# A change to a kernel

A Trainium2 kernel in Tile. Each change is traced through the code before it is run; then its result is given, and at the end why.

## The inputs

From the reference program:

~~~python
D_MODEL = 1024
BATCH = 1
SEQ = 256
DEPTH = 2
GRID_W = 64
CTX_LEN = 256
CONV_DIM = 512
CONV_WIDTH = 31
NA_HEADS = 8
NA_HEAD_DIM = 64
NA_DIM = NA_HEADS * NA_HEAD_DIM
NA_KH_MAX = 8
NA_KW = 16
C_HEADS = 16
C_KV_HEADS = 4
C_GROUP = C_HEADS // C_KV_HEADS
C_HEAD_DIM = 64
C_WINDOW = 128
C_BLOCK = 128
ROPE_BASE = 10000.0
N_GROUPS = 4
EXPERTS_PER_GROUP = 4
N_EXPERTS = N_GROUPS * EXPERTS_PER_GROUP
TOP_K = 2
D_EXPERT = 256
LN_EPS = 1e-5
NEG_INF = -1e30
kernel_name = 'hybrid_conv_natten_swa_hmoe_dit'
_drawn_inputs = setup_inputs
def setup_inputs(seed: int = 0) -> dict:
    key = jax.random.key(seed)
    ks = iter(jax.random.split(key, 32))
    f32 = jnp.float32
    n_even = (DEPTH + 1) // 2
    n_odd = DEPTH // 2
    beta = (8.0 * DEPTH) ** -0.25
    ab_cols = 2 * CONV_DIM + 3 * NA_DIM
    gqa_cols = (C_HEADS + 2 * C_KV_HEADS) * C_HEAD_DIM
    def nrm(shape, scale):
        return jax.random.normal(next(ks), shape, f32) * scale
    return {
        'x': nrm((BATCH, SEQ, D_MODEL), 1.0),
        'c': nrm((BATCH, D_MODEL), 1.0),
        'ctx': nrm((BATCH, CTX_LEN, D_MODEL), 1.0),
        'c_ctx': nrm((D_MODEL,), 1.0),
        'ada_w': nrm((DEPTH, D_MODEL, 6 * D_MODEL), 0.5 * D_MODEL ** -0.5),
        'ada_b': nrm((DEPTH, 6 * D_MODEL), 0.02),
        'ln_g': 1.0 + nrm((DEPTH, 2, D_MODEL), 0.02),
        'ln_b': nrm((DEPTH, 2, D_MODEL), 0.02),
        'ab_w_in': nrm((n_even, D_MODEL, ab_cols), D_MODEL ** -0.5),
        'ab_b_in': nrm((n_even, ab_cols), 0.02),
        'conv_w': nrm((n_even, CONV_WIDTH, CONV_DIM), CONV_WIDTH ** -0.5),
        'conv_b': nrm((n_even, CONV_DIM), 0.02),
        'conv_ln_g': 1.0 + nrm((n_even, CONV_DIM), 0.02),
        'conv_ln_b': nrm((n_even, CONV_DIM), 0.02),
        'na_rpb': nrm((n_even, NA_HEADS, 2 * NA_KH_MAX - 1, 2 * NA_KW - 1), 0.1),
        'ab_w_out': nrm((n_even, CONV_DIM + NA_DIM, D_MODEL), beta * (CONV_DIM + NA_DIM) ** -0.5),
        'ab_b_out': nrm((n_even, D_MODEL), 0.02),
        'gqa_w_in': nrm((n_odd, D_MODEL, gqa_cols), D_MODEL ** -0.5),
        'gqa_sink': nrm((n_odd, C_HEADS), 0.5),
        'gqa_w_out': nrm((n_odd, C_HEADS * C_HEAD_DIM, D_MODEL), beta * (C_HEADS * C_HEAD_DIM) ** -0.5),
        'router_group': nrm((DEPTH, D_MODEL, N_GROUPS), D_MODEL ** -0.5),
        'router_expert': nrm((DEPTH, D_MODEL, N_EXPERTS), D_MODEL ** -0.5),
        'exp_w_gate': nrm((DEPTH, N_EXPERTS, D_MODEL, D_EXPERT), D_MODEL ** -0.5),
        'exp_w_up': nrm((DEPTH, N_EXPERTS, D_MODEL, D_EXPERT), D_MODEL ** -0.5),
        'exp_w_down': nrm((DEPTH, N_EXPERTS, D_EXPERT, D_MODEL), beta * D_EXPERT ** -0.5),
    }
def setup_inputs(seed=0):
    import zlib
    import numpy as np
    out = dict(_drawn_inputs(seed))
    spreads = {}
    factors = {'ctx': 5.114,
     'ada_b': 6.403,
     'ab_b_in': 8.0,
     'conv_b': 8.0,
     'conv_ln_g': 52.905,
     'conv_ln_b': 51.701,
     'na_rpb': 64.0,
     'ab_b_out': 8.0,
     'gqa_sink': 64.0}
    for name, (base, spread) in spreads.items():
        noise = np.random.default_rng([zlib.crc32(name.encode()), seed]).standard_normal(out[name].shape)
        drawn = base * np.exp(spread * noise) if base else spread * noise
        out[name] = jnp.asarray(drawn.astype(out[name].dtype))
    for name, factor in factors.items():
        out[name] = (out[name] * factor).astype(out[name].dtype)
    return out
~~~

## The kernel

This version passes the check below. Parts that the changes do not touch are left out, as marked.

~~~python
from contextlib import ExitStack, contextmanager
from itertools import chain
import numpy as np
import concourse.bass as bass
import concourse.bacc as bacc
import concourse.tile as tile
from concourse import mybir
from concourse.bass_utils import run_bass_kernel_spmd
F32 = mybir.dt.float32
F32R = mybir.dt.float32r
BF = mybir.dt.bfloat16
I32 = mybir.dt.int32
AF = mybir.ActivationFunctionType
OP = mybir.AluOpType
# ... lines 15 to 40 left out
TAIL0 = 2
# ... lines 42 to 59 left out
    after = {}
# ... lines 61 to 102 left out
def plan1():
# ... lines 104 to 110 left out
    at = {}
    for x, c in ORDER1:
        at[x, c] = n
# ... lines 114 to 124 left out
    for u, e in enumerate(map(experts, UNITS)):
# ... lines 126 to 130 left out
        for f in range(2):
            lo = ("DVE", .6) if u == N - 1 else ("POOL", 1.25)
# ... lines 133 to 169 left out
    at = {}
    for x, c in ORDER0:
        at[x, c] = n
# ... lines 173 to 217 left out
class Kern:
    def __init__(self, ctx, tc, d, out):
        self.tc, self.nc, self.d, self.out = tc, tc.nc, d, out
        self.C = ctx.enter_context(tc.tile_pool(name="consts", bufs=1))
# ... lines 222 to 230 left out
        self.tiles = {}
        self.issued = 0
        self.after = {}
# ... lines 234 to 237 left out
        self.wq = []
        self.limit = 1 << 30
        self.W = None
# ... lines 241 to 250 left out
        self.W = old
# ... lines 252 to 292 left out
    def take(self, i=None):
        t, self.held = self.tiles.pop(min(self.tiles) if i is None else i)
        return t
    def release(self, held=None):
        held = held or self.held
        if self.lent or held[0] is self.raw:
            self.free.append(held)
        self.pump()
    def part(self, name):
        self.turn[name] ^= 1
        return self.wsp.tile([128, 2048], F32R, name=f"{name}{self.turn[name]}")
    def split(self, pool=False, n=1, bufs=None, low=False):
        w = self.take()
        h, l = bufs or (self.part("wh"), self.part("wl"))
        for i in range(n):
            s = slice(i * 2048 // n, (i + 1) * 2048 // n)
            if pool:
                self.nc.gpsimd.tensor_scalar(h[:, s], w[:, s], 1.0, 0.0, op0=OP.mult, op1=OP.add)
            else:
                self.nc.scalar.copy(h[:, s], w[:, s])
            (self.nc.gpsimd if pool or low else self.nc.vector).tensor_tensor(l[:, s], w[:, s], h[:, s].bitcast(F32), op=OP.subtract)
        self.release()
        return h, l
    def split_steps(self, n):
        w, held = self.take(), self.held
# ... lines 318 to 336 left out
    def pv(self):
        return self.ps.tile([128, 512], F32, name="pv", bufs=1)
    def aux(self):
        return self.ps.tile([128, 512], F32, name="aux", bufs=1)
# ... lines 341 to 344 left out
    def rowload(self, pool, name, src, n, bufs=1):
# ... lines 346 to 348 left out
    def load_consts(self):
# ... lines 350 to 358 left out
        self.ident = self.cb[:, C_ID:C_ID + 128]
# ... lines 360 to 366 left out
        self.rout = P.tile([128, 2, 8, 32], F32, name="rout")
# ... lines 368 to 431 left out
    def row_mod(self, p, g, j0, c, h):
        r = 32 * (j0 + h) + c
        self.nc.tensor.matmul(p, self.ident[:, r:r + 1].to_broadcast([128, 128]), self.adar[g], start=True, stop=True)
# ... lines 435 to 452 left out
    def table(self, f):
        self.nc.scalar.activation(self.C.tile([128, 1], F32, name="tab"), self.ident[:, 0:1], f)
    def transposes(self, src, k0, p=None):
        p = self.tp() if p is None else p
        for k in range(4):
            self.nc.tensor.transpose(p[:, k * 128:(k + 1) * 128], src[:, (k0 + k) * 128:(k0 + k + 1) * 128], self.ident)
        return p
    def hl_from(self, h, l, src, bias=None):
        if bias is None:
            self.nc.scalar.copy(h, src)
            self.nc.vector.tensor_tensor(l, src, h.bitcast(F32), op=OP.subtract)
        else:
            self.nc.scalar.activation(h, src, AF.Identity, bias=bias)
            self.nc.vector.scalar_tensor_tensor(l, src, bias, h.bitcast(F32), op0=OP.add, op1=OP.subtract)
    def inproj0(self, M, bo):
        nc, d, W = self.nc, self.d, self.W
# ... lines 469 to 485 left out
        w, held = self.take(), self.held
        nxt = self.part("wh"), self.part("wl")
        def cut(i):
            s = slice(i * 512, i * 512 + 512)
            nc.scalar.copy(nxt[0][:, s], w[:, s])
            nc.gpsimd.tensor_tensor(nxt[1][:, s], w[:, s], nxt[0][:, s].bitcast(F32), op=OP.subtract)
        lo = None
        for kt in range(8):
# ... lines 494 to 499 left out
            nc.scalar.copy(uh[:, kt], u)
            if lo:
                lo()
            lo = lambda kt=kt, u=u: nc.vector.tensor_tensor(ul[:, kt], u, uh[:, kt].bitcast(F32), op=OP.subtract)
        lo()
        self.release(held)
# ... lines 506 to 509 left out
        def conv(i):
# ... lines 511 to 516 left out
            for t in range(31):
                self.bgq.append(lambda t=t: tap(t))
# ... lines 519 to 533 left out
        parts = [nxt, self.split()]
        for c in range(8):
# ... lines 536 to 541 left out
            if c == 0:
# ... lines 543 to 546 left out
                nc.scalar.dma_start(self.rout, d["rout"])
# ... lines 548 to 552 left out
            parts.append(self.split())
            self.bg(TAPS_IN[c])
        pv = [self.mm() for _ in range(4)]
        for half in range(2):
            w = parts[8 + half]
            for t in range(4):
                for k in range(4):
                    kt = half * 4 + k
                    sl, ts = slice(k * 512, k * 512 + 512), slice(t * 128, t * 128 + 128)
                    self.mm3(pv[t], (uh[:, kt, ts], ul[:, kt, ts]), (w[0][:, sl], w[1][:, sl]), kt == 0, kt == 7)
            self.ada(ADA_IN[8 + half])
            self.bg(TAPS_IN[8 + half])
        for t in range(4):
            nc.scalar.copy(v[:, t, :], pv[t])
        return qT, kT, v, acc
    def attend(self, jobs, scores, vap, out, pa=None, sinks=None, hook=None):
        nc, W = self.nc, self.W
        S, P, T, R = {}, {}, {}, {}
# ... lines 571 to 573 left out
        def exps(i):
# ... lines 575 to 580 left out
            P[i] = pa[i % 4] if pa else W.tile([128, 512], F32, name="pexp", bufs=5)
# ... lines 582 to 591 left out
        def flip(i):
# ... lines 593 to 595 left out
            for k in range(nk // 128):
                nc.tensor.transpose(t[:, k * 128:(k + 1) * 128], p[:, k * 128:(k + 1) * 128], self.ident)
            T[i] = W.tile([128, 512], F32, name="pT", bufs=4)
            nc.scalar.copy(T[i][:, :nk], t[:, :nk])
        def pv(j):
            nk = jobs[j][2]
            po = self.pv()
            for k in range(nk // 128):
                for s in range(2):
                    nc.tensor.matmul(po[64 * s:64 * s + 64, :128], vap(jobs[j + s], k),
                                     T[j + s][:, k * 128:(k + 1) * 128], start=(k == 0),
                                     stop=(k == nk // 128 - 1), skip_group_check=True)
            del T[j], T[j + 1]
            return lambda: out(jobs[j], po)
        for i in range(n + 5):
# ... lines 611 to 621 left out
            if i % 2 and 0 <= i - 5 < n:
                done = pv(i - 5)
# ... lines 624 to 627 left out
    def attn0(self, M, bo, qT, kT, v, acc):
        nc, d, W = self.nc, self.d, self.W
# ... lines 630 to 634 left out
        def load_rp():
            hp = len(rp)
            rp.append(ra[:, hp % 2])
# ... lines 638 to 665 left out
        def hook(i):
            if i in WO_AT0:
                wo.append(self.split_steps(8))
# ... lines 669 to 675 left out
            if i > 32:
                banks.append(self.mm())
                nc.scalar.copy(banks[-1], bo[:, 0:512])
# ... lines 679 to 683 left out
        def cstats(t):
            p = self.tp()
            for i in range(4):
                nc.tensor.transpose(p[:, i * 128:(i + 1) * 128], acc[:, i, t // 2, t % 2 * 128:t % 2 * 128 + 128],
                                    self.ident)
# ... lines 689 to 691 left out
            nc.scalar.copy(cn[t], p)
            nc.vector.bn_stats(cst[:, t], p)
            nc.vector.bn_aggr(cmv[:, t], cst[:, t])
        def conv_ln():
# ... lines 696 to 704 left out
            for i in range(4):
                p = self.tp()
                for t in range(4):
                    nc.tensor.transpose(p[:, t * 128:(t + 1) * 128], cn[t][:, i * 128:(i + 1) * 128], self.ident)
# ... lines 709 to 712 left out
        for t in range(4):
            self.bgq.append(lambda t=t: cstats(t))
# ... lines 715 to 718 left out
    def outproj(self, l, cath, catl, tiles, order, base, hook=None, bias=None, banks=None):
        nc, T = self.nc, len(tiles)
        st, ends = {}, {}
        def bank(h):
            p = self.mm()
            if bias is not None:
                nc.scalar.copy(p, bias[:, h * 512:h * 512 + 512])
# ... lines 726 to 759 left out
        for n, g in enumerate(order[:2]):
            w = self.wq.pop(0)
# ... lines 762 to 768 left out
            if n == 0:
                self.wq.append(self.split())
                self.wq.append(self.split(bufs=[self.area(i, [2048], F32R) for i in ((0, 1) if l else (0, 2))], low=l == 0))
        name = {x: f"{x}{i}" for x, i in self.turn.items()}
        if l == 0:
            *steps, td, lg = self.tokens(tiles)
        else:
            self.lend_parts(len(self.stream), *(f"{x}{i ^ 1}" for x, i in self.turn.items()))
# ... lines 777 to 779 left out
        w = self.wq
        self.wq = []
# ... lines 782 to 814 left out
        if l:
            assert self.issued == self.at1[LENT1]
            self.free.append((self.hl, "H1", self.issued + 1))
# ... lines 818 to 823 left out
        parts = [*name.values(), *(f"{x}{i}" for x, i in self.turn.items())]
# ... lines 825 to 844 left out
    def logits(self, p, w, x):
        for kt in range(8):
            j = 32 * (kt % 4)
            self.nc.tensor.matmul(p[j:j + 32, :x(kt).shape[1]], w[:, kt], x(kt), start=(kt < 4), stop=(kt > 3),
                                  skip_group_check=True)
    def four(self, p):
        return p[:, 128:256].rearrange("p (j n) -> p n j", j=4)[:, 0:20]
    def tokens1(self):
        nc, W, P = self.nc, self.W, self.nc.gpsimd
        gb = self.affine(1)
        lg = self.C.tile([128, 2, 20], F32, name="lg")
        R = W.tile([128, 512], F32, name="pexp", bufs=5)
        R, self.lgt = R[:, :256].rearrange("p (k n) -> p k n", k=8), R[:, 256:].rearrange("p (t n) -> p t n", t=2)
        nc.vector.tensor_tensor(R, self.rout[:, 1], gb[:, 0, :, 1:2].to_broadcast([128, 8, 32]), op=OP.mult)
        td = [[], []]
        q = self.pv()
        self.logits(q, self.rout[:, 1], lambda kt: gb[:, 1, kt, 1:2])
# ... lines 862 to 868 left out
        def token(E, t, h):
            n = self.nt(2 + t)
            s = slice(h * 512, h * 512 + 512)
            x[t, h] = self.C.tile([128, 512], F32, name=("rope", "ada4")[h]) if t else W.tile([128, 512], F32, name="pexp", bufs=5)
# ... lines 873 to 879 left out
        def whole(t):
            nc.vector.tensor_scalar(lT[t], q[t][:, :128], cv, None, op0=OP.add)
            nc.tensor.transpose(q[t][:, 128:256], lT[t], self.ident)
# ... lines 883 to 885 left out
        def high(t, h):
            s = slice(h * 512, h * 512 + 512)
            nc.scalar.copy(td[0][t][:, s], x[t, h])
        def low(t, h):
            s = slice(h * 512, h * 512 + 512)
            nc.vector.tensor_tensor(td[1][t][:, s], x[t, h], td[0][t][:, s].bitcast(F32), op=OP.subtract)
        def first():
            p = turn(0)
            for h in range(2):
                nc.scalar.copy(x[0][h], p[h])
            for h in range(2):
                list(token(P, 0, h))
            q.append(self.pv())
            logits(0)
            self.m5p = [self.row_mod(self.mm(), 4, 2, 1, h) for h in range(2)]
        def second():
# ... lines 902 to 909 left out
            for h in range(2):
                nc.scalar.copy(x[1][h], p[h])
# ... lines 912 to 916 left out
            q.append(self.aux())
# ... lines 918 to 927 left out
        return first, second, td, lg
    def rows_1(self):
        nc, P = self.nc, self.nc.gpsimd
        self.gb1 = self.area(4, [2, 1024])
        for i, name in enumerate(("ln_g", "ln_b")):
# ... lines 933 to 935 left out
        for h in range(2):
            s = slice(h * 512, h * 512 + 512)
            x = self.W.tile([128, 512], F32, name="pexp", bufs=5)
# ... lines 939 to 942 left out
    def tokens(self, tiles):
        nc, C = self.nc, self.C
# ... lines 945 to 947 left out
        tT = self.part("wh").bitcast(F32).rearrange("p (a k n) -> p a k n", a=2, k=8)
        td = self.dram.tile([T * 128, 1024], F32, name="td")
        tr = self.part("wl").bitcast(F32).rearrange("p (a n) -> p a n", a=2)
# ... lines 951 to 964 left out
        def back(t):
            x = tT[:, t % 2]
            p = self.pv()
            self.logits(p, self.rout[:, l], lambda kt: x[:, kt])
            yield
            lT = self.W.tile([128, 512], F32, name="pT", bufs=4)[:, :128]
            nc.scalar.copy(lT, p[:, :128])
            q = [self.mm(), self.mm()]
            for h in range(2):
                for k in range(4):
                    nc.tensor.transpose(q[h][:, k * 128:(k + 1) * 128], x[:, 4 * h + k], self.ident)
                if h == 0:
                    nc.tensor.transpose(p[:, 128:256], lT, self.ident)
            tt = tr[:, t % 2]
            def copies():
                nc.scalar.copy(tt[:, 0:512], q[0])
                (nc.scalar.copy if t > 1 else nc.vector.tensor_copy)(tt[:, 512:1024], q[1])
# ... lines 982 to 1019 left out
    def front(self, lg, O, M, T):
        nc, V, tl = self.nc, self.nc.vector, self.small
        pr = self.pv()
        nc.tensor.matmul(pr[:, :T * 16], self.tri, M.rearrange("p t e -> p (t e)"), start=True, stop=False,
                         skip_group_check=True)
        for t in range(T - 1):
            n = T - 1 - t
            nc.tensor.matmul(pr[:, (t + 1) * 16:T * 16].rearrange("p (t e) -> p t e", e=16), self.ones,
                             M[:, t:t + 1, :].to_broadcast([128, n, 16]), start=False, stop=(t == T - 2),
                             skip_group_check=True)
        for t in range(T):
            nc.tensor.matmul(pr[:, 128:144], self.ones, M[:, t], start=(t == 0), stop=(t == T - 1),
                             skip_group_check=True)
        R = pr[:, :T * 16].rearrange("p (t e) -> p t e", e=16)
        def weights():
# ... lines 1035 to 1038 left out
            V.tensor_tensor(dg, g4, gm[:, :, None].to_broadcast([128, T, 4]), op=OP.subtract)
# ... lines 1040 to 1044 left out
            V.tensor_tensor(ew, el[:, 1], el[:, 0], op=OP.subtract)
# ... lines 1046 to 1049 left out
            wt = tl("wt", [2, T])
            V.scalar_tensor_tensor(wt[:, 0], ew, 1.0, gp, op0=OP.add, op1=OP.mult)
            V.reciprocal(wt[:, 0], wt[:, 0])
            V.tensor_tensor(wt[:, 1], wt[:, 0], ew, op=OP.mult)
            yield wt
        weights = weights()
        return R, pr[:, 128:144], lambda: next(weights)
    def rank_key(self, pcnt, R, M, T, tl, key0):
# ... lines 1058 to 1066 left out
        V.tensor_tensor(c2, by(key, 0), by(key, 1), op=OP.is_gt)
        V.reduce_sum(posn, c2, axis=AX.X)
        V.tensor_tensor(c2, by(posn, 0), by(e16, 1), op=OP.is_equal)
        V.tensor_tensor(c2, c2, by(e16, 0), op=OP.mult)
        V.reduce_sum(perm, c2, axis=AX.X)
        V.tensor_copy(pi, perm)
        def room(tab):
# ... lines 1074 to 1079 left out
            V.tensor_tensor(left, cnt, left, op=OP.subtract)
# ... lines 1081 to 1089 left out
    def route(self, lg):
        nc, W, C, V = self.nc, self.W, self.C, self.nc.vector
# ... lines 1092 to 1100 left out
        rt = dict(idx=idx, dst=dst, O=O, cs=tl("cs", [E]))
# ... lines 1102 to 1105 left out
        def make(s, mask, n):
            for k in range(2):
                nc.scalar.mul(B[:, k, 0, :, :n], mask[:, k], cb[:, C_PID:C_PID + 1])
                V.tensor_tensor(B[:, k, 1, :, :n], mask[:, k], tau[:, :, None].to_broadcast([128, T, n]), op=OP.mult)
                nc.scalar.copy(B[:, k, 3, :, :n], mask[:, k])
                if k:
                    nc.scalar.copy(B[:, k, 2, :, :n], mask[:, k])
# ... lines 1113 to 1128 left out
        def late():
# ... lines 1130 to 1157 left out
            rt["wt"] = weights()
# ... lines 1159 to 1177 left out
    def gate_up(self, p, x, w, k):
        n = len(w)
        for kt in (2 * k, 2 * k + 1):
            for j, w_j in enumerate(w):
                r = slice(128 // n * j, 128 // n * (j + 1))
                self.nc.tensor.matmul(p[r], x(kt)[:, r], w_j[:, kt % 4 * 512:kt % 4 * 512 + 512], start=(kt == 0),
                                      stop=(kt == 7), skip_group_check=True)
    def h_t(self, h, p):
        for k in range(2):
            self.nc.tensor.transpose(p[:, k * 128:(k + 1) * 128], h[:, k * 128:(k + 1) * 128], self.ident)
        yield
        hT = self.W.tile([128, 2, 128], F32, name="hT", bufs=2)
        self.nc.scalar.copy(hT, p[:, :256].rearrange("p (k s) -> p k s", k=2))
        yield hT
    def down(self, p, hT, w, f):
        n = len(w)
        for k in range(2):
            o = k * 1024 + f * 512
            for j, w_j in enumerate(w):
                s = slice(128 // n * j, 128 // n * (j + 1))
                self.nc.tensor.matmul(p[s], hT[:, k, s], w_j[:, o:o + 512], start=(k == 0), stop=(k == 1),
                                      skip_group_check=True)
    def moe(self, td, rt, m5base, m5rows, consts):
        nc, W, V = self.nc, self.W, self.nc.vector
        S, N = 512, len(UNITS0)
# ... lines 1203 to 1206 left out
        def chunks(d, u, c):
            e = UNITS0[u]
            for x in experts(e):
                if (x, c) not in d:
                    d[x, c] = self.take(self.at0[x, c]), self.held
            w = [d[x, c][0] for x in e]
            def give():
                for x in experts(e):
                    if last(x)(u):
                        self.release(d.pop((x, c))[1])
# ... lines 1217 to 1223 left out
        def tr(u, h):
# ... lines 1225 to 1228 left out
            (V.tensor_copy if h else nc.scalar.copy)(X[u][:, 4 * h:4 * h + 4], p)
            yield
        def mm(u, k):
            if k == 0:
                P[u] = self.pv() if u % 2 else self.aux()
# ... lines 1234 to 1245 left out
            for x in self.h_t(hs.pop(u), self.mm()):
                hT[u] = x
                yield
        def rows(u):
            ys[u] = m5rows(rt["cs"][:, u:u + 1], self.last[u][0] if u in self.last else None)
            yield
        def down(u, f):
            w, give = chunks(dw, u, 2)
            p = self.mm()
            self.down(p, hT[u], w, f)
            if f:
                give()
            yield
            if u == N - 1:
                end.append(p)
                if f == 0:
# ... lines 1262 to 1271 stand in the diff
                V.tensor_tensor(ys[u][:, s], p, ys[u][:, s], op=OP.mult)
            yield
        def scatter(u):
            self.scatter(yd, ys.pop(u), rt["dst"][:, u:u + 1], S, st)
            yield
        def turn(u):
            (b, held), o = self.borrow(), W.tile([128, 2, 4, 128], F32, name="rgb")
            self.last[u] = b[:, :1024], b[:, 1024:1536], held
            slot, mask = rt["last"]
            w = self.C.tile([128, 2, 4], F32, name="wlast")
            V.tensor_tensor(w, rt["wt"], mask[:, :, :, u], op=OP.mult)
            for k in range(2):
                for t in range(4):
                    i = V.tensor_scalar(o[:, k, t], self.cb[:, C_IOTA:C_IOTA + 128], slot[:, k, t:t + 1], w[:, k, t:t + 1],
# ... lines 1286 to 1291 stand in the diff
                self.limit = self.end0
                self.pump()
            yield
            p = self.mm()
            for t in range(4):
                for k in range(2):
                    nc.tensor.matmul(p[:, t * 128:t * 128 + 128], o[:, k, t], self.ident, start=(k == 0), stop=(k == 1),
                                     skip_group_check=True)
            yield
            nc.scalar.copy(self.last[u][1], p)
            yield
        def loads(t):
            self.join_load(yd, t)
            if t in (1, 3):
                self.limit = self.end0 + (2 if t > 1 else 1)
                self.pump()
# ... lines 1308 to 1330 left out
    def scatter(self, yd, y, dst, S, st=None):
        i = self.nc.gpsimd.indirect_dma_start(out=yd[:, :], out_offset=bass.IndirectOffsetOnAxis(ap=dst, axis=0),
                                              in_=y, in_offset=None, bounds_check=2 * S - 1, oob_is_err=False)
        if st is not None:
            for o in st:
                self.tc.declare_no_dep(i.ins, o.ins, reason="rows of other tokens")
            st.append(i)
    def overflow(self, T, S, td, rt, m5rows):
        nc, tc, W, V = self.nc, self.tc, self.W, self.nc.vector
        some = nc.values_load(rt["xi"][0:1, 16:17], min_val=0, max_val=16 * T)
        with tc.If(some > 0):
            for e in range(16):
                n = nc.values_load(rt["xi"][0:1, e:e + 1], min_val=0, max_val=T)
                with tc.If(n > 0):
                    ws = [r[0].tile([128, 2048], F32, name=r[1]) for r in self.free[:3]]
                    for i, w in enumerate(ws):
# ... lines 1347 to 1349 left out
                    wt = W.tile([128, 2, T], F32, name="ovw")
                    V.tensor_tensor(wt, rt["wt"], rt["O"][:, :, :, e], op=OP.mult)
                    V.tensor_tensor(wt[:, 0], wt[:, 0], wt[:, 1], op=OP.add)
                    with tc.For_i(0, n, 1):
                        V.tensor_scalar(ov, ov, -128.0, None, op0=OP.add)
                        p = self.pv()
# ... lines 1356 to 1364 left out
                        for h in range(2):
                            nc.scalar.copy(x[:, 4 * h:4 * h + 4], self.transposes(xg, 4 * h).rearrange("p (k s) -> p k s", k=4))
                        V.tensor_scalar(f[:, 0], f[:, 0], 256.0, None, op0=OP.is_ge)
                        p = self.aux()
# ... lines 1369 to 1373 left out
                        *_, hT = self.h_t(sl, self.pv())
# ... lines 1375 to 1382 left out
                        for t in range(T):
                            V.tensor_scalar(c[:, 0, t], self.cb[:, C_IOTA:C_IOTA + 128], ov[:, t:t + 1], wt[:, 0, t:t + 1],
                                            op0=OP.is_equal, op1=OP.mult)
                            nc.tensor.transpose(p[:, t * 128:t * 128 + 128], c[:, 0, t], self.ident)
                        nc.scalar.copy(c[:, 1], p.rearrange("p (t n) -> p t n", t=T))
# ... lines 1388 to 1394 left out
        W, V = self.W, self.nc.vector
# ... lines 1396 to 1403 left out
    def route1(self, lg, m5):
        nc, W, V = self.nc, self.W, self.nc.vector
# ... lines 1406 to 1410 left out
        for h in range(2):
            nc.scalar.copy(m5[:, h * 512:h * 512 + 512], self.m5p[h])
        tw = tl("tw", [T, 16, 2])
        nc.gpsimd.tensor_copy(tw[:, :, :, 0], cb[:, C_TOK:C_TOK + 2][:, :, None].to_broadcast([128, T, 16]))
        def onehot(a, b):
            G = self.C.tile([128, T, 256], F32R, name="rout")
# ... lines 1417 to 1457 left out
        V.tensor_tensor(pg, pos.rearrange("p k t -> p (k t)")[:, :, None].to_broadcast([128, 2 * T, 4]),
                        cb[:, C_G4:C_G4 + 4][:, None].to_broadcast([128, 2 * T, 4]), op=OP.subtract)
        def slots(g):
            return onehot(*([pg[:, k * T + t, g:g + 1] for t in range(T)] for k in range(2)))
        wt = weights()
        V.tensor_tensor(tmp[:, 0], is_p, wt[:, :, :, None].to_broadcast([128, 2, T, 16]), op=OP.mult)
        V.tensor_tensor(tw[:, :, :, 1], tmp[:, 0, 0], tmp[:, 0, 1], op=OP.add)
        tb = tl("tb", [len(UNITS), 2])
        rt = dict(slots=slots, O=O, tok=tb[:, :, 0], w=tb[:, :, 1], wt=wt)
        def table(G, u):
            p = self.tp()
            n, o = len(UNITS[u]), 128 * (u % 2)
            for j, e in enumerate(UNITS[u]):
                r = slice(128 // n * j, 128 // n * (j + 1))
                for t in range(T):
                    nc.tensor.matmul(p[r, 0:2], G[:, t, o + r.start:o + r.stop].bitcast(F32), tw[:, t, e], start=(t == 0),
                                     stop=(t == T - 1), skip_group_check=True)
            return p
        def copy(p, u):
            V.tensor_copy(tb[:, u], p[:, 0:2])
        def rest():
            rt["Rs"], rt["xi"] = room(cb[:, C_TAB + 16:C_TAB + 32])
        rt.update(table=table, copy=copy, rest=rest)
# ... lines 1481 to 1487 left out
    def moe1(self, td, route, m5):
        nc, W, V = self.nc, self.W, self.nc.vector
        iota = self.cb[:, C_IOTA + 1:C_IOTA + 257]
        acc = [[self.mm() for f in range(2)] for t in range(2)]
        X = [self.hl.tile([128, 8, 256], F32, name="H0")]
        N = len(UNITS)
        G = {0: next(route)}
        def rows(g, kt):
            n = min(256, 128 * (N - 2 * g))
            p = self.fetch(td, G[g], kt, n)
            if (g, kt) == (1, 0):
                X.append(self.hl.tile([128, 8, 256], F32, name="H1"))
            yield
            (nc.vector.tensor_copy if kt % 2 and g else nc.scalar.copy)(X[g % 2][:, kt, :n], p)
# ... lines 1502 to 1505 left out
        rt = next(route)
        self.table(AF.Silu)
        P, gu, hs, hT, dw, Cs, ys, gb = {}, {}, {}, {}, {}, {}, {}, []
        def mm(u, k):
            e = experts(UNITS[u])
            if k == 0:
                P[u] = self.aux()
            if k % 2 == 0:
                gu[u] = {x: (self.take(self.at1[x, k // 2]), self.held) for x in e}
            o = 128 * (u % 2)
            self.gate_up(P[u], lambda kt: X[u // 2 % 2][:, kt, o:o + 128], [gu[u][x][0] for x in UNITS[u]], k)
            if k % 2:
                for _, held in gu.pop(u).values():
                    self.release(held)
            yield
        def act(u):
            sl = W.tile([128, 256], F32, name="sl", bufs=2)
            nc.scalar.activation(sl, P[u][:, 0:256], AF.Silu)
            if u == N - 1:
                assert self.issued == len(self.stream)
                r = self.free.pop(0)
                gb.append(r[0].tile([128, 2, 1024], F32, name=r[1]))
                for i, name in enumerate(("ln_g", "ln_b")):
# ... lines 1529 to 1535 left out
        def h_t(u):
            for x in self.h_t(hs.pop(u), self.pv()):
# ... lines 1538 to 1540 left out
            Cs[u] = W.tile([128, 256], F32R, name="C", bufs=2)
            V.tensor_scalar(Cs[u], iota, rt["tok"][:, u:u + 1], None, op0=OP.is_equal)
            yield
        def down(u, f):
            if f == 0:
                dw[u] = {x: (self.take(self.at1[x, 2]), self.held) for x in experts(UNITS[u])}
            p = self.aux() if (u, f) == (N - 1, 1) else self.pv()
            self.down(p, hT[u], [dw[u][x][0] for x in UNITS[u]], f)
            if f:
                for _, held in dw.pop(u).values():
                    self.release(held)
# ... lines 1552 to 1556 left out
            hi = W.tile([128, 512], F32R, name="yh", bufs=2)
            nc.scalar.copy(hi, y)
            yield
            lo = W.tile([128, 512], F32R, name="yl", bufs=2)
            (V if u == N - 1 else nc.gpsimd).tensor_tensor(lo, y, hi.bitcast(F32), op=OP.subtract)
            ys[u, f] = hi, lo
            yield
        def comb(u, f):
            for i, y in enumerate(ys[u, f]):
                for t in range(2):
                    nc.tensor.matmul(acc[t][f], Cs[u][:, t * 128:t * 128 + 128], y, start=False,
                                     stop=(u == N - 1 and i == 1), skip_group_check=True)
            del ys[u, f]
            yield
# ... lines 1571 to 1573 left out
        def table(u):
            p = rt["table"](G[u // 2], u)
            yield
            rt["copy"](p, u)
# ... lines 1578 to 1591 left out
        kinds = dict(mm=mm, act=act, hT=h_t, C=onehot, down=down, comb=comb, slots=slots, table=table, rows=rows, rest=rest,
# ... lines 1593 to 1601 left out
    def overflow1(self, td, rt, m5, acc, end):
        nc, tc, W, V = self.nc, self.tc, self.W, self.nc.vector
        T = 2
        iota = self.cb[:, C_IOTA:C_IOTA + 256]
        some = nc.values_load(rt["xi"][0:1, 16:17], min_val=0, max_val=32)
        with tc.If(some > 0):
            for e in range(16):
                n = nc.values_load(rt["xi"][0:1, e:e + 1], min_val=0, max_val=2)
                with tc.If(n > 0):
                    ws = [r[0].tile([128, 2048], F32, name=r[1]) for r in self.free[:3]]
                    for i, w in enumerate(ws):
# ... lines 1613 to 1618 left out
                    V.tensor_tensor(we[:, :, 1], rt["O"][:, 0, :, e], rt["wt"][:, 0], op=OP.mult)
                    V.tensor_tensor(wk, rt["O"][:, 1, :, e], rt["wt"][:, 1], op=OP.mult)
                    V.tensor_tensor(we[:, :, 1], we[:, :, 1], wk, op=OP.add)
                    with tc.For_i(0, n, 1):
                        V.tensor_scalar(ov, ov, -128.0, None, op0=OP.add)
                        G = self.C.tile([128, T, 256], F32R, name="rout")
                        for t in range(T):
                            V.tensor_scalar(G[:, t, :128], iota[:, :128], ov[:, t:t + 1], None, op0=OP.is_equal)
                        X = self.hl.tile([128, 8, 256], F32, name="H0")
                        for kt in range(8):
                            (nc.scalar.copy if kt % 2 else V.tensor_copy)(X[:, kt, :128], self.fetch(td, G, kt, 128))
                        tb = self.pv()
# ... lines 1631 to 1634 left out
                        p = self.aux()
# ... lines 1636 to 1641 left out
                        *_, h = self.h_t(sl, self.pv())
                        C = W.tile([128, 256], F32R, name="C", bufs=2).bitcast(F32)
                        V.tensor_scalar(C, self.cb[:, C_IOTA + 1:C_IOTA + 257], tw[:, 0:1], None, op0=OP.is_equal)
                        for f in range(2):
# ... lines 1646 to 1651 left out
                            for t in range(T):
                                nc.tensor.matmul(acc[t][f], C[:, t * 128:t * 128 + 128], y, start=False, stop=True,
                                                 skip_group_check=True)
            end()
    def resid(self, l, tiles):
        nc = self.nc
        x = {}
        def load(h):
            x[h] = self.W.tile([128, 2, 512], F32, name="rgb")
            for i, name in enumerate(("ln_g", "ln_b")):
                a = self.d[name][l, 0, h * 512:h * 512 + 512]
                (nc.scalar if h else nc.gpsimd).dma_start(x[h][:, i], bass.AP(tensor=a.tensor, offset=a.offset, ap=[[0, 128], [1, 512]]))
        def step(h, row, first):
            if first:
# ... lines 1666 to 1670 left out
        for h in range(2):
            o += [lambda h=h, i=i, row=r: step(h, row, i == 0) for i, (_, r, _) in enumerate(tiles)]
            if h == 0:
                o.append(lambda: load(1))
        return o
    def join_load(self, yd, t):
        if t == 0:
            self.zs = {}
        self.zs[t] = z, _ = self.borrow()
        v = yd.rearrange("(k s) n -> s k n", k=2)
        for k in range(2):
            self.nc.sync.dma_start(z[:, k * 1024:(k + 1) * 1024], v[t * 128:(t + 1) * 128, k])
    def join_first(self, t, wt, pool):
        n, z, w = self.nt(t), self.zs[t][0][:, 0:1024], wt[:, 0, t:t + 1]
        if pool:
            self.nc.gpsimd.tensor_scalar(z, z, w, 0.0, op0=OP.mult, op1=OP.add)
            self.nc.gpsimd.tensor_tensor(n, n, z, op=OP.add)
        else:
            self.nc.vector.scalar_tensor_tensor(n, z, w, n, op0=OP.mult, op1=OP.add)
# ... lines 1690 to 1701 stand in the diff
        snk = self.rowload(C, "snk", self.d["sink"], 16)
        yield
        sng = C.tile([128, 16], F32, name="sng")
        nc.vector.tensor_scalar(sng, snk, -1.0, None, op0=OP.mult)
        mk = [C.tile([128, 128], BF, name=f"mk{i}") for i in range(2)]
        idb = C.tile([128, 128], BF, name="idb")
        nc.vector.tensor_copy(idb, self.ident)
        for i, o in enumerate((C_MA, C_MB)):
            nc.vector.tensor_copy(mk[i], self.cb[:, o:o + 128])
        self.sink = snk, sng, mk, idb
        yield
    def affine1(self):
        nc = self.nc
        self.gbu = gb = self.C.tile([128, 2, 8, 2], F32, name="gbt")
        for i in range(2):
            v = self.lnc[:, 0, 1, i]
            nc.vector.tensor_tensor(gb[:, i], self.mods[1][:, 1], v[:, :, None].to_broadcast([128, 8, 2]), op=OP.mult)
        nc.vector.tensor_tensor(gb[:, 1], gb[:, 1], self.mods[1][:, 0], op=OP.add)
    def u1(self, wt):
        nc, W = self.nc, self.W
# ... lines 1722 to 1737 left out
        def half(t, h):
            c, ts = t // 2, slice(t * 128, t * 128 + 128)
            p = self.transposes(self.nt(t), 4 * h)
            f = W.tile([128, 512], F32, name="pT", bufs=4).rearrange("p (k n) -> p k n", k=4)
            for k in range(4):
                kt = 4 * h + k
                q, a, b = p[:, k * 128:(k + 1) * 128], gb[:, 0, kt, c:c + 1], gb[:, 1, kt, c:c + 1]
                if t == 3 and h:
                    nc.vector.tensor_scalar(f[:, k], q, a, b, op0=OP.mult, op1=OP.add)
                else:
                    nc.scalar.activation(f[:, k], q, AF.Identity, bias=b, scale=a)
            yield
            hi = self.uh[h][:, :, ts]
            if t > 1:
                nc.gpsimd.tensor_scalar(hi, f, 1.0, 0.0, op0=OP.mult, op1=OP.add)
            else:
                nc.scalar.copy(hi, f)
            yield
            nc.vector.tensor_tensor(self.ul[h][:, :, ts], f, hi.bitcast(F32), op=OP.subtract)
# ... lines 1757 to 1774 stand in the diff
            next(a)
            if t < 3:
                rs = sums(t + 1)
            next(a)
            if t < 3:
# ... lines 1780 to 1791 stand in the diff
                next(b)
            if t:
                yield t - 1
        for *_, held in self.last.values():
            self.release(held)
        yield 3
        for held in self.held1:
            self.release(held)
    def inproj1(self, u1):
        nc, W, d = self.nc, self.W, self.d
        cos, sin = self.rope[:, 0], self.rope[:, 1]
        rpm = self.cb[:, C_RPM:C_RPM + 128]
        lat = slice(256, 512)
        v = self.area(4, [4, 256])
        def rope(dst, src, t2=None):
# ... lines 1807 to 1814 left out
        w = self.wq.pop(0)
        for t in u1:
# ... lines 1817 to 1823 left out
            nc.scalar.copy(v[:, t, :], p[:, :256])
# ... lines 1825 to 1831 left out
        def k_finish(i, s):
            r = W.tile([128, 512], F32, name="pT", bufs=4)[:, :256]
            list(rope(r, s[:, 256:512]))
            for gl in range(2):
                g = 2 * i + gl
                q, o = slice(64 * gl, 64 * gl + 64), slice(64 - 64 * gl, 128 - 64 * gl)
                for src, ks in ((s[q, 0:256], slice(0, 256)), (r[q], lat)):
                    nc.scalar.copy(kh[q, g, ks], src)
                    nc.scalar.copy(kh[o, g, ks], src)
                    for dst in (q, o):
                        nc.vector.tensor_tensor(kl[dst, g, ks], src, kh[q, g, ks].bitcast(F32), op=OP.subtract)
        def q_finish(i, s, r=None, t2=None):
            r = W.tile([128, 512], F32, name="pT", bufs=4)[:, :256] if r is None else r
            yield from rope(r, s, t2)
            for e in range(2):
                nc.scalar.copy(q2[i // 4][64 * e:64 * e + 64, i % 4, e], r[64 * e:64 * e + 64])
            yield
            for e in range(2):
                q, o = slice(64 * e, 64 * e + 64), slice(64 - 64 * e, 128 - 64 * e)
                z = q2[i // 4][:, i % 4, e]
                nc.vector.tensor_tensor(z[o], r[q], z[q].bitcast(F32), op=OP.subtract)
# ... lines 1853 to 1856 left out
        nxt = self.wq.pop(0)
        self.table(AF.Exp)
        steps = []
        for h in range(2):
            hs = slice(h * 512, h * 512 + 512)
            gb = self.nt(h).rearrange("p (i n) -> p i n", i=2)
            for i, name in enumerate(("ln_g", "ln_b")):
                a = d[name][0, 1, hs]
                nc.scalar.dma_start(gb[:, i], bass.AP(tensor=a.tensor, offset=a.offset, ap=[[0, 128], [1, 512]]))
            steps.append(lambda gb=gb: nc.gpsimd.tensor_scalar(gb, gb, ALPHA, 0.0, op0=OP.mult, op1=OP.add))
            for row in (2, 3):
                n = self.nt(row)[:, hs]
                for x, op in ((gb[:, 0], OP.mult), (gb[:, 1], OP.add)):
                    steps.append(lambda n=n, x=x, op=op: nc.gpsimd.tensor_tensor(n, n, x, op=op))
        pend, ends = None, []
        for c in range(5):
            w = nxt
            if c < 4:
                nxt = self.split(n=4)
            for e in range(2):
                i = 2 * (c - 1) + e
                p = proj(w, e * 128, slice(0, 512) if c == 0 else lat)
                if c < 4:
                    s = W.tile([128, 512], F32, name="pexp", bufs=5)
# ... lines 1881 to 1897 left out
                else:
                    ends.append(q_finish(i, s, r, t2))
        assert not steps
        return q2, kh, kl, v, chain(*ends)
    def attn1(self, q2, kh, kl, v, ends, m2):
        nc, W, d = self.nc, self.W, self.d
# ... lines 1904 to 1907 left out
        def scores(j):
# ... lines 1909 to 1912 left out
            nc.tensor.matmul(p, q, kh[:, g], start=True, stop=False, skip_group_check=True)
            nc.tensor.matmul(p, q, kl[:, g], start=False, stop=False, skip_group_check=True)
            o = 384 if qt == 0 else 256
            nc.tensor.matmul(p[:, o:o + 128], idb, mk[qt], start=False, stop=True, skip_group_check=True)
# ... lines 1917 to 1925 left out
        def hook(i):
# ... lines 1927 to 1930 left out
            if i in WO_AT:
                wo.append(self.split_steps(8))
# ... lines 1933 to 1936 left out
            if i >= 22:
                self.ada_flush()
                g, r = self.rows1
                for o, a, j, k in ((m2, 3, 0, 22), (g, 4, 0, 26), (r, 3, 2, 30)):
                    if i in (k, k + 2):
                        self.bcast_mod(o, a, j, 1, self.aux, 1.0 if o is g else None, [(i - k) // 2])
# ... lines 1943 to 1975 left out
    def mix1(self):
        nc, V = self.nc, self.nc.vector
        with self.phase("m1a"):
            a = self.inproj1(self.u1(self.rts[0]["wt"]))
# ... lines 1980 to 1991 left out
    def run(self):
# ... lines 1993 to 1996 left out
        def exp0(base):
# ... lines 1998 to 2002 left out
            for e, c in ORDER0:
                self.at0[e, c] = base + len(o)
                o.append(chunk(e, c))
            return o
        def exp1(base):
# ... lines 2008 to 2012 left out
            for e, c in ORDER1:
                self.at1[e, c] = base + len(o)
                o.append(chunk(e, c))
# ... lines 2016 to 2018 left out
        for i in range(10):
            st += ada[na:na + ADA_IN[i]]
            if i < 8:
                st.append(d["w0"][i + 2])
            na += ADA_IN[i]
        wo = [d["wo0"][i] for i in (1, 0, 2, 3)]
        for i in range(32):
            if i in WO_AT0:
                st.append(wo.pop(0))
# ... lines 2028 to 2035 left out
        for i, n in enumerate(ADA_IN1):
# ... lines 2037 to 2039 left out
        for i in range(32):
            if i in WO_AT:
                st.append(wo.pop(0))
# ... lines 2043 to 2055 left out
        with self.phase("e0") as W:
# ... lines 2057 to 2062 left out
            for h in range(2):
                a, b = (self.ident[:, r:r + 1] for r in (32 * (2 + h), 32 * (2 + h) + 1))
                nc.gpsimd.tensor_copy(one[:, h:h + 1], a)
                nc.gpsimd.tensor_tensor(one[:, 2 + h:3 + h], b, a, op=OP.subtract)
            def m5base(i):
# ... lines 2068 to 2071 left out
                nc.scalar.copy(o[:, h * 512:(h + 1) * 512], p)
# ... lines 2073 to 2079 left out
            w, held = self.take(), self.held
            b = [self.borrow(F32R, False) for _ in range(2)]
            (hi, lo), self.held1 = (t for t, _ in b), [r for _, r in b]
            nc.scalar.copy(hi, w)
            def split():
                nc.gpsimd.tensor_tensor(lo, w, hi.bitcast(F32), op=OP.subtract)
                self.release(held)
            self.wq, self.split1 = [(hi, lo)], split
            self.recall()
        with self.mixer():
            td, lg = self.mix1()
            with self.phase("e1") as W:
# ... lines 2092 to 2105 left out
                def centre(t, f):
                    s = slice(f * 512, f * 512 + 512)
                    V.scalar_tensor_tensor(self.nt(2 + t)[:, s], acc[t][f], mv[:, t, 0:1], gb[:, 0, s], op0=OP.subtract, op1=OP.mult)
# ... lines 2109 to 2131 left out
def _const_blob():
# ... lines 2133 to 2136 left out
    part = (i // 32) * 32 + (i % 32 + 16) % 32
    c[part, C_RPM + i] = 1.0
# ... lines 2139 to 2152 left out
    for l, o in enumerate((C_KEY, C_KEY1)):
# ... lines 2154 to 2157 left out
    for u, e in enumerate(UNITS):
# ... lines 2159 to 2162 left out
    for u, e in reversed(list(enumerate(UNITS0))):
        for j, x in reversed(list(enumerate(e))):
# ... lines 2165 to 2188 left out
def kernel(**inputs):
    a = {k: np.asarray(v) for k, v in inputs.items()}
# ... lines 2191 to 2200 left out
    rout = np.concatenate([a["router_group"], a["router_expert"], np.zeros((2, 1024, 12), f)], 2)
    gu = np.concatenate([a["exp_w_gate"], a["exp_w_up"]], 3).reshape(2, 16, 8, 128, 512).transpose(0, 1, 3, 2, 4)
    dn = a["exp_w_down"].reshape(2, 16, 2, 128, 1024).transpose(0, 1, 3, 2, 4)
    ins = dict(
# ... lines 2205 to 2207 left out
        rpb=_rpb_tiles(a["na_rpb"][0]), rout=rout.reshape(2, 8, 128, 32).transpose(2, 0, 1, 3),
# ... lines 2209 to 2213 left out
    ins = {k: np.ascontiguousarray(v, dtype=f) for k, v in ins.items()}
    nc = bacc.Bacc("TRN2", target_bir_lowering=False, num_devices=1)
    d = {k: nc.dram_tensor(k, v.shape, F32, kind="ExternalInput").ap() for k, v in ins.items()}
# ... lines 2217 to 2220 left out
~~~

## The check

Each version is built for the chip and then run in the instruction-level simulator with its race detector on. The run must end, and the outputs must be finite and agree with the reference within bounds. A version can fail by a data race, a semaphore race, a deadlock, NaN or inf, wrong values, a read of memory that it has not written, or a refusal by the build. The simulator fills memory that was never written with NaN and refuses most reads of bytes that still belong to an earlier tile. Tile gives a tile its slot at its first write; tiles of one tag take their slots in the order in which the code first writes them, while other ready work may be reordered; a deadlock over slots is found when the kernel is built. The race detector takes semaphore waits and drains, with what follows from them, as order. Queue order serves between TensorE's matmuls and transposes, except in the row-tile case below; on another engine it does not order a compute instruction's write after an earlier compute instruction's read, whatever the distance. It also counts as data races, when nothing orders them, two engines on one PSUM bank and 32-partition quadrant, reads included; two matmuls from different row tiles of one tiling mode into one bank and quadrant; and two Pool instructions in which different Q7 cores both read or both write the same 16 partitions, the cores being counted from each operand's start partition. A wait on an engine's compute instruction covers its earlier compute instructions. Most reads of SBUF or PSUM bytes last written under another tensor's name are refused, padding included.

## Change 1, to the kernel above

~~~diff
--- before.py
+++ after.py
@@ -1262,10 +1262,10 @@
                     yield
                     return
                 self.first = [self.mm() for h in range(2)]
+                self.join(0, self.first)
                 for i in range(TAIL0 - 1):
                     self.comb(0, i, self.first)
                 self.overflow(4, S, td, rt, m5rows)
-                self.join_first(0, rt["wt"], False)
                 self.join_first(1, rt["wt"], True)
             for f, p in enumerate(end) if u == N - 1 else ((f, p),):
                 s = slice(f * 512, f * 512 + 512)
@@ -1286,6 +1286,7 @@
                                         op0=OP.is_equal, op1=OP.mult)
             if u == N - 2:
                 self.affine1()
+                self.join_weights(rt["wt"])
             if u == N - 1:
                 for k in range(1, 3):
                     self.after[self.end0 - k] = i.ins.name
@@ -1690,12 +1691,24 @@
     def comb(self, t, i, p):
         y, c, _ = list(self.last.values())[i]
         for h in range(2):
-            self.nc.tensor.matmul(p[h], c[:, t * 128:t * 128 + 128], y[:, h * 512:h * 512 + 512], start=(i == 0),
-                                  stop=(i == TAIL0 - 1), skip_group_check=True)
+            self.nc.tensor.matmul(p[h], c[:, t * 128:t * 128 + 128], y[:, h * 512:h * 512 + 512],
+                                  start=(i == 0 and t not in self.joins), stop=(i == TAIL0 - 1), skip_group_check=True)
         return p
+    def join_weights(self, wt):
+        d = self.C.tile([128, 4, 128], F32, name="rout")
+        self.joins = {0: ((0, d[:, 0]),(1, d[:, 1]),)}
+        for t, js in self.joins.items():
+            for k, x in js:
+                self.nc.vector.tensor_scalar(x, self.ident, wt[:, k, t:t + 1], None, op0=OP.mult)
+    def join(self, t, p):
+        for i, (k, x) in enumerate(self.joins[t]):
+            for h in range(2):
+                o = k * 1024 + h * 512
+                self.nc.tensor.matmul(p[h], x, self.zs[t][0][:, o:o + 512], start=(i == 0), stop=False, skip_group_check=True)
     def join_second(self, t, wt):
         n, (z, held) = self.nt(t), self.zs.pop(t)
-        self.nc.vector.scalar_tensor_tensor(n, z[:, 1024:2048], wt[:, 1, t:t + 1], n, op0=OP.mult, op1=OP.add)
+        if t not in self.joins:
+            self.nc.vector.scalar_tensor_tensor(n, z[:, 1024:2048], wt[:, 1, t:t + 1], n, op0=OP.mult, op1=OP.add)
         self.release(held)
     def attn1_consts(self):
         nc, C = self.nc, self.C
@@ -1757,18 +1770,23 @@
             yield
         def comb(t, p):
             ps[t] = p
+            if t in self.joins:
+                self.join(t, p)
             for i in range(TAIL0):
                 self.comb(t, i, p)
         ps = {0: self.comb(0, TAIL0 - 1, self.first)}
         comb(1, [self.mm(), self.mm()])
-        comb(2, [self.pv(), self.aux()])
         self.join_second(0, wt)
+        w, held = self.take(), self.held
+        lo, hi = self.part("wh"), self.part("wl")
+        nc.scalar.copy(hi, w)
         norm(0, sums(0))
-        self.join_second(1, wt)
         self.split1()
         for t in range(2, 4):
             self.join_first(t, wt, True)
-        self.wq.append(self.split(pool=True))
+        nc.gpsimd.tensor_tensor(lo, w, hi.bitcast(F32), op=OP.subtract)
+        self.release(held)
+        self.wq.append((hi, lo))
         lo = []
         for t in range(4):
             a, b = half(t, 0), half(t, 1)
@@ -1780,12 +1798,15 @@
                 norm(t + 1, rs)
             if t:
                 next(lo.pop())
-            if t < 2:
-                self.join_second(t + 2, wt)
             next(b)
             next(b)
             if t == 0:
+                comb(2, [self.pv(), self.aux()])
+                self.join_second(1, wt)
+            if t == 1:
                 comb(3, [self.mm(), self.mm()])
+                self.join_second(2, wt)
+                self.join_second(3, wt)
             next(a)
             lo.append(b)
             if t == 3:
~~~

### Trace

1. The diff, in order.
   - In `moe.down`, for the last unit: `self.join(0, self.first)` is added before the first `comb`, and `join_first(0, ..., False)` goes. This touches two `mm` PSUM banks and `zs[0]`.
   - In `turn`, `u == N - 2`: `self.join_weights(rt["wt"])` is added.
   - In `comb`, `start` becomes `i == 0 and t not in self.joins`.
   - `join_weights` is new: a `self.C` tile, tag "rout", [128, 4, 128] F32, with two diagonal blocks written by VectorE.
   - `join` is new: four fp32 matmuls per token tile. `join_second` skips its VectorE add for `t` in `joins`.
   - In `u1`: `comb(2)`, `join_second(1)`, `join_second(2)` and `join_second(3)` move into the loop. The pooled `split` is unrolled as a ScalarE copy and a Pool subtract, and the parts "wh" and "wl" exchange roles.

2. Accumulation in `self.first`. `joins = {0: ((0, d[:, 0]), (1, d[:, 1]))}`.
   - For i = 0 (k = 0), h = 0 and 1: offsets 0 and 512, `start=True`, on `p[0]` and `p[1]`.
   - For i = 1 (k = 1): offsets 1024 and 1536, `start=False`.
   - `comb(0, 0, first)`, from `range(TAIL0 - 1)` = range(1), now has `start=False` because 0 is in `joins`.
   - In `u1`, `self.comb(0, TAIL0 - 1, self.first)` has i = 1, `start=False`, `stop=True`.
   
   Each bank has exactly one start, and it comes first. The Trainium skill's PSUM page says that the first matmul clears the bits and later ones add, which fits. For t = 1, 2 and 3, `i == 0` still starts.

3. Value of the join. `x` is `ident * wt[:, k, 0:1]`, a diagonal, so `x.T @ z` scales row s by `wt[s, k]`. Both halves k = 0 and k = 1 of `zs[0]` are included, so dropping `join_first(0)` and the add in `join_second(0)` loses nothing, provided that `sums` reads `ps[0]` together with `nt(0)`. Those lines are left out, but `ps[0]` was already the carrier of the `last` units. Operands are SBUF fp32, with 512 output columns in one bank: legal.

4. Who writes the join's operands? `zs[0]` comes from `join_load(yd, 0)`, issued by `loads(0)`; where it falls against `down(N - 1, 1)` in the schedule is left out. The old code read `zs[0]` at the same spot in `join_first(0)`, just after `overflow` rather than before it. `rt["wt"]` is already read in `turn` by `V.tensor_tensor(w, rt["wt"], ...)`, so it exists when `join_weights` runs.

5. Where does the new tile `d` live? It is `self.C.tile([128, 4, 128], F32, name="rout")`, and C is `tile_pool(name="consts", bufs=1)`. Its size is 4·128·4 = 2048 bytes per partition. `load_consts` has `self.rout = P.tile([128, 2, 8, 32], F32, name="rout")`: 2·8·32·4 = 2048 bytes, the same tag. The binding of P is left out. The other users, `G = self.C.tile([128, T, 256], F32R, name="rout")` in `route1` and in `overflow1`, also take 2048 bytes, so the tag serves as one slot handed from the router table to the one-hot tiles. Space does not grow. The question is whether the router table is finished when `d` takes the slot.

6. Readers of `self.rout`. Layer 0: `self.logits(p, self.rout[:, l], ...)` in `tokens.back`, inside the first `outproj`, before `moe`. Layer 1, in `tokens1`: `nc.vector.tensor_tensor(R, self.rout[:, 1], gb[...])`, and `self.logits(q, self.rout[:, 1], lambda kt: gb[:, 1, kt, 1:2])`. The printed code loads the table once, `nc.scalar.dma_start(self.rout, d["rout"])` in `inproj0`, for both layers. No printed line loads or rebinds it afterwards.

7. When does `tokens1` run against `join_weights`? `join_weights` runs in `turn(N - 2)` of phase "e0". `tokens1` returns `first, second, td, lg`, and its helpers build layer-1 tokens from `nt(2 + t)`. `run` obtains `td, lg = self.mix1()` after "e0", within `self.mixer()`. So both layer-1 reads of `self.rout` are later in the code than the first write of `d`.

   With one slot, `d`'s first `tensor_scalar` needs the old tile released, and a release follows all of that tile's accessors, the two in `tokens1` included.

8. Could the scheduler pull the `tokens1` reads ahead and so free the slot? The table for `R` depends on `gb = self.affine(1)`, i.e. modulation from c rather than on tokens. But `R` is a "pexp" tile of the layer-1 phase, and tiles of a tag are first written in code order, so it follows `attn1`'s `pexp` tiles, whose exponentials need layer-1 queries. The second reader is the matmul into `q = self.pv()`: the "pv" tag has `bufs=1`, and its slot must pass through `comb(2, [self.pv(), self.aux()])` in `u1` and every `po = self.pv()` in `attend`. Those matmuls take their values from layer-1 attention.

   Layer-1 attention takes `kh`, `kl` and `v` from `inproj1`, thus from `u1`. `u1` normalises token tile 0 from `self.first`, and that accumulation opens with `join(0)`, which reads `d[:, 0]`. The chain is: `d` waits for the release of `self.rout`; the release waits for `tokens1`'s logits; those wait for the attention; the attention waits for `join(0)`; and `join(0)` waits for `d`. It closes on itself.

9. Does shifting the allocation point help? The slot is taken at first write, and here `join_weights` writes at once through `self.nc.vector.tensor_scalar(x, ...)`. The consumer `join(0)` precedes `mix1` in every order, so no delay of that write breaks the chain. The G tiles do not show the same trouble: `route1` takes `lg`, the result of `tokens1`.

10. The remaining moves in `u1`, briefly. `self.take()` comes earlier, after `join_second(0)`; whether a chunk is issued by then depends on `limit` and `pump` lines left out. The pair is `lo` from "wh" and `hi` from "wl", appended as `(hi, lo)` before `lo = []` rebinds the name, so the queue keeps the right tiles. `hi` is copied on ScalarE before Pool subtracts it, and Tile tracks that dependency. `comb(2)` now takes pv and aux after tile 0's early steps, before `sums(2)`, which belongs to trip t = 1. `join_second(2)` and `join_second(3)` run at t = 1; `norm(2)` is issued in that same trip, before them. Whether `sums(2)` or `norm(2)` reads `nt(2)` is in lines left out, so missing `zs[2]` k = 1 values are a possible second fault, met only by a version that builds.

11. Weighing. The slot cycle on "rout" rests on printed lines: one buffer, a live tile with readers in `tokens1`, and a dependent of the new tile standing between. The one gap is that P in `load_consts` is not shown to be `self.C`; the shared name and equal 2048 bytes support it strongly. The cycle holds on every schedule and is met at build, before any value is computed, so it ranks above the possible ordering fault of step 10. The forecast is a deadlock over the slot, found by the build.

Verdict before the run: it deadlocks (chance of passing: 7 in 100).

### Result

The version deadlocked.

~~~text
DeadlockException: Deadlock detected!
Tile rout_3386 (needed by I-3387, InstTensorScalarPtr from kernel.py::1702) is waiting for a slot of tag 'rout' (without tag= or offset=, a tile's tag is its name) of pool 'consts' (bufs=1); all of that tag's slots are held by rout_96.
If the tiles on a line above must be live at the same time, raise bufs= for their tag or give some of them another tag.
  line 2239, in kernel: with tile.TileContext(nc) as tc, ExitStack() as ctx:
~~~

## Trying a fix

Step 8 found it: rout_96 is the router table that tokens1 still reads; rout_3386 is d, first written by I-3387 in join_weights. A repair needs other bytes: columns 1536:2048 of turn's b. Step 10's ordering slip reaches tiles 1 and 2, whose diagonals fit there.

~~~diff
--- before.py
+++ after.py
@@ -1287,5 +1287,5 @@
             if u == N - 2:
                 self.affine1()
-                self.join_weights(rt["wt"])
+                self.join_weights(rt["wt"], b[:, 1536:2048].rearrange("p (j n) -> p j n", j=4))
             if u == N - 1:
                 for k in range(1, 3):
@@ -1695,7 +1695,6 @@
                                   start=(i == 0 and t not in self.joins), stop=(i == TAIL0 - 1), skip_group_check=True)
         return p
-    def join_weights(self, wt):
-        d = self.C.tile([128, 4, 128], F32, name="rout")
-        self.joins = {0: ((0, d[:, 0]),(1, d[:, 1]),)}
+    def join_weights(self, wt, d):
+        self.joins = {0: ((0, d[:, 0]), (1, d[:, 1])), 1: ((1, d[:, 2]),), 2: ((1, d[:, 3]),)}
         for t, js in self.joins.items():
             for k, x in js:
~~~

No new tile is made, so the router table keeps its slot and space stays equal. b is released only after the loop of u1, past every join. The four blocks fill 512 columns. Tiles 1 and 2 now get their second half in PSUM before their sums, and tile 3 is added before its own. The risk is the earlier first write of b and the left-out schedule, which may hide another deadlock or race; a pass is likelier than not. Chance of passing: 73 in 100.

The patched version passed the check.

The pass confirms that diagonals in columns 1536:2048 of `b` clear the deadlock; the patched version was not run on a chip. It cures the fault, keeps the change, and ties the diagonals to the time that `b` is held. The joins for tiles 1 and 2 were not tested alone. "Step 10's ordering slip reaches tiles 1 and 2" guesses at the left-out reads of `sums` and `norm`, so it is likely, not shown.

## Why change 1 failed

The message names the slot that is awaited. The rule that decides the case is that a tag with `bufs=1` has one slot, so a new tile waits for all accessors of the old one. None of those accessors may depend on the new tile. Before the change the printed `G` tiles kept to this, since `route1` takes `lg`, a result of `tokens1`, after the table's last printed reader.

The likely second fault has another rule: a term added to a token row by `join_second` must be there before `sums` reads that row. Before the change each such call came ahead of its tile's `sums`.

On a chip. The build stops while the instructions are being ordered, so no program exists and nothing reaches a chip.

The trace in hindsight. Steps 7 and 8 decided it. Step 1 is wrong on one point: `join_second(2)` and `join_second(3)` were already in the loop, under `if t < 2`; the first moves from trip 0 to trip 1, after `comb(3, ...)`, the second only later within trip 1. The deadlock does not turn on it. The message settles step 5's doubt: an earlier "rout" tile does hold the one slot in 'consts'. Step 8's remark that `R` follows attention's "pexp" tiles rested on left-out lines; the "pv" route is enough, though the call of `tokens1` is left out too. Step 11 is therefore wrong to call the binding of P "the one gap".

Step 10's second fault is too narrow, and no run tested it: `join_second(1)` also moved, behind `sums(1)` and `norm(1)` of trip 0, so tiles 1 and 2 both likely miss the k = 1 term in their sums. What `sums` and `norm` read is left out. The patched version puts both terms into PSUM through `join`, in `comb(1)` ahead of the loop and in `comb(2)` on trip 0.

To carry over. When a change takes a new tile under a tag with `bufs=1` whose slot is held, list every later read or write of the tile that holds it, and check whether any of them depends on the new tile, through data, through queue order or through the slots of another tag.
